# A change to a kernel

A Trainium2 kernel in Tile. Each change is traced through the code before it is run; then its result is given, and at the end why.

## The inputs

From the reference program:

~~~python
D_MODEL = 2048
BATCH = 1
SEQ = 256
DEPTH = 2
N_MIXERS = 2
N_GDN_LAYERS = (DEPTH + 1) // 2
N_DSA_LAYERS = DEPTH // 2
GDN_QK_HEADS = 16
GDN_V_HEADS = 32
GDN_DK = 128
GDN_DV = 128
GDN_CONV = 4
GDN_CHUNK = 64
GDN_QK_W = GDN_QK_HEADS * GDN_DK
GDN_V_W = GDN_V_HEADS * GDN_DV
GDN_IN_W = 2 * GDN_QK_W + 2 * GDN_V_W + 2 * GDN_V_HEADS
DSA_HEADS = 16
DSA_KV_HEADS = 4
DSA_GROUP = DSA_HEADS // DSA_KV_HEADS
DSA_DH = 128
IDX_HEADS = 16
IDX_DIM = 128
TOPK_MAX = 256
Q_BLOCK = 128
DSA_IN_W = DSA_HEADS * DSA_DH + 2 * DSA_KV_HEADS * DSA_DH + IDX_HEADS * IDX_DIM + IDX_DIM + IDX_HEADS
N_BUCKETS = 32
MAX_DISTANCE = 128
D_FF = 5120
FFN_CONV = 3
PLE_DIM = 256
DN_ALPHA = (2.0 * DEPTH) ** 0.25
DN_BETA = (8.0 * DEPTH) ** -0.25
LN_EPS = 1e-5
RMS_EPS = 1e-6
kernel_name = "hybrid_gdn_dsa_convglu_deepnorm"
~~~

The reference program's inputs, by name, type and shape:

~~~text
x: float32 [1, 256, 2048]
p: float32 [2, 1, 256, 256]
gdn_w_in: float32 [1, 2048, 12352]
gdn_conv_w: float32 [1, 4, 8192]
gdn_a_log: float32 [1, 32]
gdn_dt_bias: float32 [1, 32]
gdn_norm_g: float32 [1, 128]
gdn_w_o: float32 [1, 4096, 2048]
dsa_w_in: float32 [1, 2048, 5264]
dsa_kidx_ln_g: float32 [1, 128]
dsa_kidx_ln_b: float32 [1, 128]
dsa_w_o: float32 [1, 2048, 2048]
rel_bias: float32 [32, 16]
ln1_g: float32 [2, 2048]
ln1_b: float32 [2, 2048]
ffn_w_gate: float32 [2, 2048, 5120]
ffn_w_up: float32 [2, 2048, 5120]
ffn_conv_w: float32 [2, 3, 5120]
ffn_w_down: float32 [2, 5120, 2048]
ln2_g: float32 [2, 2048]
ln2_b: float32 [2, 2048]
ple_w_proj: float32 [2, 256, 2048]
ple_w_gate: float32 [2, 2048, 2048]
~~~

## The kernel

This version passes the check below. Parts that the changes do not touch are left out, as marked.

~~~python
import itertools
import math
from contextlib import ExitStack
import numpy as np
import concourse.bass as bass
from concourse import mybir
F32 = mybir.dt.float32
F32R = mybir.dt.float32r
I32 = mybir.dt.int32
AF = mybir.ActivationFunctionType
ALU = mybir.AluOpType
PSUM = bass.MemoryType.PSUM
DRAM = bass.MemoryType.DRAM
P = 128
S = 256
# ... lines 16 to 45 left out
    large = 16 + (np.log(f / np.float32(16)) / np.float32(math.log(8.0)) * np.float32(16)).astype(np.int32)
    b = np.where(d < 16, d, np.minimum(large, 31))
    return c, (np.arange(32)[:, None] == b[None, :]).astype(np.float32)
def bcast(ap, n, axis):
    dims = [list(x) for x in ap.ap]
    dims.insert(axis, [0, n])
    return bass.AP(tensor=ap.tensor, offset=ap.offset, ap=dims)
class Trunk:
    def __init__(self, nc, tc, ctx, t):
        self.low_last = False
        self.nc, self.tc, self.t = nc, tc, t
        pool = lambda **k: ctx.enter_context(tc.tile_pool(**k))
        self.const = pool(name="const", bufs=1)
        self.hl = pool(name="hl", bufs=3)
        self.xtp = pool(name="xtp", bufs=1)
# ... lines 61 to 67 stand in the diff
        cst = self.cst = self.cp.tile([P, C_CMIN - P], F32, tag="cst", name="cst")
        self.tri = cst[:, C_TRI - P:C_TRI - P + P]
        self.xinit = cst[:, C_XINIT - P:C_XINIT - P + 256]
        self.ones = cst[:, C_ONES - P:C_ONES - P + P]
        self.rep = cst[:, C_REP - P:C_REP - P + P]
# ... lines 73 to 84 stand in the diff
    def weights(self, src, rows, nk, *cols, own=None):
        key = (src.tensor.name, src.offset, rows, cols)
        if key in self.ready:
            return self.ready.pop(key)
        nc = self.nc
        shape = [P, nk, sum(n for _, n in cols)]
        raw = self.wp.tile(shape, F32, tag="raw", name="raw")
        o = 0
        for c0, n in cols:
            nc.sync.dma_start(out=raw[:, :, o:o + n],
                              in_=src[rows:rows + nk * P, c0:c0 + n].rearrange("(k p) n -> p k n", p=P))
            o += n
        hi, lo = own or (self.hl.tile(shape, F32R, tag=k, name=k) for k in ("hi", "lo"))
        with self.tc.high_priority(offset=W_AHEAD):
            act = nc.scalar.activation(hi, raw, AF.Copy)
            ins = nc.vector.tensor_tensor(lo, raw, hi.bitcast(F32), op=ALU.subtract)
        if self.first:
            for y, to in zip((act, ins), self.first):
                self.after(y, to)
            self.first = ()
        self.split_by = act, ins
        return hi, lo
    def early(self, *args, own=None):
        src, rows, nk, *cols = args
        self.ready[src.tensor.name, src.offset, rows, tuple(cols)] = self.weights(*args, own=own)
    def gemm_t_steps(self, src, c0, n, x, done, kt=KT):
        nc = self.nc
# ... lines 112 to 118 stand in the diff
                turns = ("lo", "hi") if k0 and self.low_last else ("hi", "lo")
                self.low_last = turns[1] == "lo"
                for part in turns:
                    stop = part == turns[1]
                    for k in range(nk):
                        last = stop and k0 + k == kt - 1
                        for (o, m), q in zip(nt, ps):
                            if part == "hi":
                                ins = nc.tensor.matmul(q[:m, :], hi[:, k, o:o + m],
                                                       x[:, k0 + k].rearrange("p a b -> p (a b)"),
                                                       start=k0 + k == 0, stop=last)
                            else:
                                ins = nc.tensor.matmul(q[:m, S:], lo[:, k, o:o + m], x[:, k0 + k, 0, :],
                                                       start=False, stop=last)
                        self.tail = self.recent = ins
                        if k == nk - 1 or (part == "hi" and k % 2):
                            next(self.inter, None)
                if k0 + nk < kt:
                    yield
            for (o, m), q in zip(nt, ps):
                done((c - c0 + o) // P, q[:m, :])
            yield
    def gemm_steps(self, src, c0, n, x, kt, done, also=(), end=1, held=None, pin=False):
# ... lines 142 to 148 stand in the diff
            last = group[-1] == starts[-1]
            parts = []
            for k0 in group:
                m = min(nk, kt - k0)
                hi, lo = self.weights(src, k0 * P, m, *cols)
                parts += [(k0 + k, hi[:, k, :], lo[:, k, :]) for k in range(m)]
            if last and held is not None:
                held()
            behind = self.last if last and (pin or held is not None) else None
            for halves in ((0,), (1,)) if last else (range(2),):
                for k, hi, lo in parts:
                    for a in halves:
                        xh, xl = (x(k)[:, j, a * P:(a + 1) * P] for j in range(2))
                        ins = nc.tensor.matmul(ps[a][:, :n], xh, hi, start=k == 0, stop=False)
                        if behind is not None:
                            self.after(ins, behind)
                        self.before = self.recent = nc.tensor.matmul(ps[a][:, :n], xl, hi, start=False, stop=False)
                    next(self.inter, None)
                for k, hi, lo in parts:
                    for a in halves:
                        self.last = self.recent = nc.tensor.matmul(ps[a][:, :n], x(k)[:, 0, a * P:(a + 1) * P], lo,
# ... lines 170 to 173 left out
            yield
    def parted(self, pool, name, n):
        a = self.big.tile([P, 32, 2, S], F32R, tag="big", name=name + "A")
        b = pool.tile([P, n - 32, 2, S], F32R, tag=name + "B", name=name + "B") if n > 32 else None
# ... lines 178 to 187 left out
    def fold(self, pool, out, ps):
        nc = self.nc
        m = ps.shape[0]
        t = pool.tile([P, S], F32, tag="fold", name="fold", bufs=2)
        nc.scalar.activation(t[:m], ps[:, S:], AF.Copy)
        nc.vector.tensor_tensor(out, ps[:, :S], t[:m], op=ALU.add)
    def split(self, hi, lo, src):
        return (self.nc.scalar.activation(hi, src, AF.Copy),
                self.nc.vector.tensor_tensor(lo, src, hi.bitcast(F32), op=ALU.subtract))
    def to_xT(self, xT, x, a, k0, to=None):
        ps = self.sp.tile([P, 4, P], F32, tag="sp", name="t_ps")
        for k in range(4):
            self.turned = self.nc.tensor.transpose(ps[:, k], x[:, k * P:(k + 1) * P], self.ident)
            if to is not None:
                self.after(self.turned, to)
        return self.split(xT[:, k0:k0 + 4, 0, a * P:(a + 1) * P], xT[:, k0:k0 + 4, 1, a * P:(a + 1) * P], ps)
    def rows(self, pool, src, n, tag, bufs=1, start=None):
        r = pool.tile([P, n], F32, tag=tag, name=tag, bufs=bufs)
        ins = self.nc.gpsimd.dma_start(out=r, in_=bass.AP(tensor=src.tensor, offset=src.offset, ap=[[0, P], [1, n]]))
        if start is not None:
            self.after(ins, start, sync=True)
        return r
    def residual(self, xb, ps, st):
        self.nc.vector.scalar_tensor_tensor(xb, xb, ALPHA, ps, op0=ALU.mult, op1=ALU.add)
# ... lines 212 to 218 left out
    def rsqrt(self, pool, z, n):
# ... lines 220 to 226 left out
        for _ in range(3):
# ... lines 228 to 231 left out
    def scale_of(self, pool, st, a):
# ... lines 233 to 241 left out
        for _ in range(3):
# ... lines 243 to 247 left out
    def layer_norm(self, pool, g, b, gb, copies):
        nc, x, xT = self.nc, self.x, self.xT
        (_, r0, nm0), (m1, r1, _) = self.scales
        with self.tc.high_priority():
            parts, lows, pieces = [], [], []
            for k0, n in ((0, 2), (2, 2), (4, 4), (8, 4), (12, 4)):
                x0 = x[:, 0, k0 * P:(k0 + n) * P]
                pieces.append(nc.scalar.activation(x0, x0, AF.Identity, scale=r0, bias=nm0))
            for k0 in range(0, KT, 2):
                n = 2 if k0 < 4 else 0 if k0 % 4 else 4
                if n:
                    x1 = x[:, 1, k0 * P:(k0 + n) * P]
                    ins = nc.vector.tensor_scalar(x1, x1, m1, r1, op0=ALU.subtract, op1=ALU.mult)
                    if k0 >= 4:
                        self.after(pieces[k0 // 4 + 1], parts[k0 // 4 - 1])
                        self.after(ins, lows[k0 // 4 - 1])
                ps = self.sp.tile([P, 2, S], F32, tag="bk" if k0 % 4 else "sp", name="n_ps")
                for k in range(2):
                    for a in range(2):
                        ins = nc.tensor.transpose(ps[:, k, a * P:(a + 1) * P],
                                                  x[:, a, (k0 + k) * P:(k0 + k + 1) * P], self.ident)
                        self.after(ins, self.last if k0 else self.before)
                xb = pool.tile([P, 2, S], F32, tag="xb", name="xb", bufs=2)
                for k in range(2):
                    gk, bk = gb[:, k0 + k:k0 + k + 1], gb[:, KT + k0 + k:KT + k0 + k + 1]
                    if k0 or not k:
                        ins = nc.scalar.activation(xb[:, k], ps[:, k], AF.Identity, scale=gk, bias=bk)
                        if k0 < 4 and not k:
                            self.after(copies[k0 // 2], ins)
                    else:
                        nc.vector.tensor_scalar(xb[:, k], ps[:, k], gk, bk, op0=ALU.mult, op1=ALU.add)
                parts.append(ins)
                for k in range(2) if not k0 else (slice(0, 2),):
                    hi, lo = (xT[:, k0:k0 + 2, j][:, k] for j in range(2))
                    nc.vector.tensor_copy(hi, xb[:, k])
                    low = nc.vector.tensor_tensor(lo, xb[:, k], hi.bitcast(F32), op=ALU.subtract)
                lows.append(low)
                if k0 == 2:
                    for y, to in zip(self.split_by, (ins, low)):
                        self.after(y, to)
        def affine(pool, nb, start, bufs=1):
# ... lines 289 to 296 left out
    def gdn_gates(self, pool, w, gk):
        nc, t = self.nc, self.t
        ab, dt, al, gr = w[:64, 0:S], w[:, 256:288], w[:, 288:320], w[:64, 320:448]
# ... lines 300 to 303 left out
        self.after(nc.scalar.activation(al, al, AF.Exp), self.halves[0])
        yield
        ps = self.sp.tile([P, 2, 64], F32, tag="sp", name="ab_ps")
# ... lines 307 to 312 left out
        nc.scalar.activation(e, e, AF.Exp, scale=-1.0)
# ... lines 314 to 325 left out
        nc.scalar.activation(self.beta, ps[:, :, 32:64], AF.Exp, scale=-1.0)
        nc.vector.tensor_scalar(self.beta, self.beta, 1.0, None, op0=ALU.add)
        nc.vector.reciprocal(self.beta, self.beta)
        self.gc = gk.tile([P, 2, 32], F32, tag="gc", name="gc")
        self.ngc = gk.tile([P, 2, 32], F32, tag="ngc", name="ngc")
        self.gout = gk.tile([P, 32], F32, tag="go", name="go")
        g64 = g.rearrange("p a h -> p (a h)")
        pc = self.sp.tile([P, 256], F32, tag="sp", name="gc_ps")
        nc.tensor.matmul(pc[:, 0:64], self.tri, g64, start=True, stop=True)
        nc.tensor.matmul(pc[:, 64:96], self.ones, g[:, 0], start=True, stop=True)
        nc.tensor.matmul(pc[:64, 128:256], g64, self.tri, start=True, stop=True)
        nc.vector.tensor_copy(self.gc.rearrange("p a h -> p (a h)"), pc[:, 0:64])
        nc.vector.tensor_scalar(self.ngc, self.gc, -1.0, None, op0=ALU.mult)
        nc.vector.tensor_tensor(self.gout, pc[:, 64:96], self.gc[:, 0], op=ALU.subtract)
        nc.vector.tensor_copy(gr, pc[:64, 128:256])
        self.grow = self.dr.tile([64, P], F32, tag="grow", name="grow", bufs=1)
        nc.gpsimd.dma_start(out=self.grow, in_=gr)
    def gdn(self, ahead):
        nc, tc, t = self.nc, self.tc, self.t
        oT = self.oT = self.big.tile([P, 32, 2, S], F32R, tag="big", name="oT")
        with tc.tile_pool(name="gk", bufs=1) as gk, tc.tile_pool(name="gw", bufs=1) as pool:
            cw = gk.tile([P, 4, 64], F32, tag="cw", name="cw")
            ng = gk.tile([P, 1], F32, tag="ng", name="ng")
            xs = [pool.tile([P, 4, S], F32, tag=k, name="x_in", bufs=2 if k == "qd" else 1)
                  for k in ("qd", "qd", "zs", "u")]
            w = pool.tile([P, 1024], F32, tag="L", name="gates")
            def load(nb):
                k0 = 4 * nb
                if not nb:
                    src, shape = t["gdn_w_in"], [P, 4, 256]
                    raw = self.wp.tile(shape, F32, tag="raw", name="raw")
                    tiles = [self.hl.tile(shape, F32R, tag=k, name=k) for k in ("hi", "lo")]
                    self.ready[src.tensor.name, src.offset, 0, ((2048, 256),)] = tiles
                for k in (0, 2):
                    nc.sync.dma_start(out=xs[nb][:, k:k + 2], in_=t["x_t"][:, k0 + k:k0 + k + 2])
                    if not nb:
                        nc.sync.dma_start(out=raw[:, k:k + 2], in_=src[k * P:(k + 2) * P, 2048:2304].rearrange(
                            "(k p) n -> p k n", p=P))
                for k in (0, 2):
                    hi, lo = (self.xT[:, k0 + k:k0 + k + 2, j] for j in range(2))
                    self.halves = self.split(hi, lo, xs[nb][:, k:k + 2])
                    if not nb:
                        self.split(*(x[:, k:k + 2] for x in tiles), raw[:, k:k + 2])
                later = {0: [(w[:, 256 + 32 * i:288 + 32 * i], bass.AP(tensor=t[k].tensor, offset=t[k].offset,
                                                                       ap=[[0, P], [1, 32]]))
                             for i, k in enumerate(("gdn_dt_bias", "gdn_a_log"))],
# ... lines 372 to 374 left out
                for out, src in later:
                    self.after(nc.gpsimd.dma_start(out=out, in_=src), self.halves[0], sync=True)
# ... lines 377 to 379 left out
    def gdn_groups(self, pool, gk, cw, ng, oT, load, gates, ahead):
# ... lines 381 to 384 left out
        LB = pool.tile([P, 2, 6, P], F32, tag="LB", name="LB")
        nc.gpsimd.memset(LB, 0.0)
        pair = lambda c, b: (0, 3, 5)[c] + b - c - 1
        pads = [pool.tile([P, 3 + S], F32, tag=f"pd{i}", name=f"pd{i}") for i in range(2)]
        for pd in pads:
            nc.gpsimd.memset(pd[:, 0:3], 0.0)
        h4 = range(4)
        pause = lambda n: itertools.repeat(None, n)
        five = lambda ap: ap.rearrange("p (j r) t -> p j r t", r=2)
        def conv(n0, out):
            def done(n, ps):
                pd = pads[n % 2]
                self.fold(pool, pd[:, 3:], ps)
                ac = pool.tile([P, S], F32, tag="ac", name="ac", bufs=2)
                w = cw[:, :, n0 + n]
                nc.scalar.activation(ac, pd[:, 3:], AF.Identity, scale=w[:, 3:4])
                for k in (2, 1, 0):
                    nc.vector.scalar_tensor_tensor(ac, pd[:, k:k + S], w[:, k:k + 1], ac, op0=ALU.mult, op1=ALU.add)
                o = out(n)
                block = lambda a: ac[:, a * P:(a + 1) * P].rearrange("p (b i) -> p b i", b=4)
                for o, c in zip(o, (block(0), block(1))) if isinstance(o, list) else ((o, ac),):
# ... lines 406 to 454 stand in the diff
                def tile(n):
                    if not n:
                        s[x] = pool.tile([P, 2, S], F32, tag=x, name=x)
                    return s[x][:, n]
                return tile
            steps = (self.gemm_t_steps(w_in, 2048 + 256 * g, 256, self.xT, conv(16 + 2 * g, out("k"))),
                     self.gemm_t_steps(w_in, 256 * g, 256, self.xT, conv(2 * g, out("q"))))
            if not g:
                for nb in range(4):
                    load(nb)
                    if nb:
                        next(steps[1])
                    self.first = self.halves
                    next(steps[0])
                next(steps[1])
                next(gates)
            for i, x in enumerate(steps):
                for j, _ in enumerate(x):
# ... lines 473 to 475 left out
        def gram(k, y, pin=True):
            p1 = self.sp.tile([P, 2, S], F32, tag="sp", name="g1_ps")
            p2 = self.sp.tile([P, 2, P], F32, tag="sp", name="g2_ps")
            for j in range(2):
                for ins in (nc.tensor.matmul(p1[:, j], k[:, j, 0:P], y[:, j], start=True, stop=True),
                            nc.tensor.matmul(p2[:, j], k[:, j, P:S], y[:, j, P:S], start=True, stop=True)):
                    if pin:
                        self.behind(ins)
            return p1, p2
        def sums(s):
            g = s["g"]
            small = lambda tag, *shape: pool.tile([P, *shape], F32, tag=tag, name=tag, bufs=2)
            ss, ik = small("ss", 4), small("ik", 4)
            s["gram"] = gram(s["k"], s["k"], g > 0)
            for a, ps in enumerate(s["gram"]):
                for h in range(2):
                    d = pool.tile([P, P], F32, tag="sqs", name="dg")
                    nc.vector.scalar_tensor_tensor(d, ps[:, h, 0:P], 1.0, self.ident, op0=ALU.mult, op1=ALU.mult,
                                                   accum_out=ss[:, 2 * h + a:2 * h + a + 1])
            yield
            c, x8 = s["c"], s["x8"] = small("c", 2, 2, 2), small("x8", 2, 8)
            nc.vector.tensor_scalar(ss, ss, 4 * RMS_EPS, None, op0=ALU.add)
            rk = self.rsqrt(pool, ss, 4)
            nc.vector.tensor_tensor(ik, rk, rk, op=ALU.mult)
            jar = lambda ap: bcast(ap.rearrange("p (j a) -> p a j", a=2), 2, 3)
            beta = self.beta[:, :, 4 * g:4 * g + 4].rearrange("p a (j r) -> p a j r", r=2)
            nc.vector.tensor_tensor(c, beta, jar(ik), op=ALU.mult)
            flat = lambda ap: ap.rearrange("p a j r -> p (a j r)")
            nc.vector.tensor_scalar(x8[:, 1], flat(c), -1.0, None, op0=ALU.mult)
# ... lines 505 to 530 stand in the diff
            for h in range(2):
                for a in range(2):
                    self.behind(nc.tensor.matmul(pss[:, 2 * h + a:][:, 0:1], s["sq"][:, h, a * P:(a + 1) * P],
                                                 self.ones[:, 0:1], start=True, stop=True))
            ps8 = self.sp.tile([P, 16, 4], F32, tag="sp", name="s8_ps")
            self.behind(nc.tensor.matmul(ps8.rearrange("p e h -> p (e h)"), self.rep, s["xm"].rearrange("p b e -> p (b e)"),
                                         start=True, stop=True))
            xh = pool.tile([P, 16, 4], F32, tag="xm", name="xh")
            nc.vector.tensor_tensor(xh, ps8, bcast(self.blk, 16, 1), op=ALU.mult)
            s8 = s["s8"] = pool.tile([P, 4, 2, 2], F32, tag="s8", name="s8", bufs=2)
            nc.vector.tensor_reduce(s8.rearrange("p b q a -> p (b q a)"), xh, axis=mybir.AxisListType.X, op=ALU.add)
# ... lines 542 to 551 stand in the diff
            nc.vector.tensor_tensor(five(s["qo"]), bcast(p1[:, :, P:S], 2, 2), five(s["qo"]), op=ALU.mult)
            yield from pause(3)
            nc.vector.tensor_tensor(five(s["n21"]), bcast(rr, 2, 2), five(s["n21"]), op=ALU.mult)
        def substitute(s):
            ld = s["ld"]
            xi = pool.tile([P, 8, 32], F32, tag="xi", name="xi")
            tmp = pool.tile([P, 8, 32], F32, tag="xt", name="xt")
            nc.gpsimd.tensor_copy(xi, self.xinit.rearrange("p (c j) -> p c j", c=8))
            for i in range(31):
                w, m = 31 - i, i // 4 + 1
                nc.gpsimd.tensor_tensor(tmp[:, :m, :w], bcast(ld[:, i + 1:, i], m, 1),
                                        xi[:, :m, i:i + 1].to_broadcast([P, m, w]), op=ALU.mult)
                nc.gpsimd.tensor_tensor(xi[:, :m, i + 1:], xi[:, :m, i + 1:], tmp[:, :m, :w], op=ALU.subtract)
            tt = s["tt"] = self.dr.tile([8, 4, 8, 4, 32], F32, tag="tt", name="tt")
            for e in range(4):
                nc.gpsimd.dma_start(out=tt[:, :, :, e].rearrange("q b c j -> (q b) c j"), in_=xi[32 * e:32 * e + 32])
        def inverses(s):
            for h in h4:
                nc.gpsimd.dma_start(out=pm[32 * h:32 * h + 32, :, :, 32 * h:32 * h + 32].rearrange("p a b j -> p (a b) j"),
# ... lines 571 to 577 stand in the diff
            steps = self.gemm_t_steps(w_in, 4096 + 512 * g, 512, self.xT,
                                      conv(32 + 4 * g, lambda n: [x[:, :, n] for x in v]))
            if not g:
                next(steps)
                next(gates, None)
# ... lines 583 to 591 stand in the diff
            self.go_(steps)
            def turn(a):
                vs = pool.tile([P, 4, P], F32, tag="vs", name="vs")
                ps = self.sp.tile([P, 4, P], F32, tag="bk" if a else "sp", name="v_ps")
                for b in range(4):
                    self.behind(nc.tensor.transpose(ps[:, b], v[a][:, b].rearrange("p h i -> p (h i)"), self.ident))
                for b in range(4):
                    nc.scalar.activation(vs[:, b], ps[:, b], AF.Identity, scale=s["s8"][:, b, 0, a:a + 1])
                s["vs"] = vs
            s["v1"], s["turn"] = v[1], turn
            return [lambda: turn(0)]
        def zgate(s, rest):
            zs = s["zs"] = pool.tile([P, 2, 512], F32, tag="zs", name="zs")
            def done(a, ps):
                nc.scalar.activation(zs[:, a], ps, AF.Tanh, scale=0.5)
                nc.vector.scalar_tensor_tensor(zs[:, a], zs[:, a], 1.0, ps, op0=ALU.add, op1=ALU.mult)
            for j, _ in enumerate(self.gemm_steps(w_in, 8192 + 512 * s["g"], 512, lambda k: self.xT[:, k], KT, done)):
                if rest:
                    rest.pop(0)()
        def solve(s):
            u = s["u"] = pool.tile([P, 2, 4, P], F32, tag="u", name="u")
            bank = lambda name: self.sp.tile([P, P], F32, tag="bk", name=name)
            for a in range(2):
                if a:
                    ps = self.sp.tile([P, 4, 4, 32], F32, tag="bk", name="x_ps")
                    for h in h4:
                        self.behind(nc.tensor.matmul(ps[:, :, h], u[:, 0, h],
                                                     s["n21"][:, h].rearrange("p (b i) -> p b i", b=4),
                                                     start=True, stop=True))
                    with self.tc.high_priority():
                        nc.vector.scalar_tensor_tensor(s["v1"], ps, -2.0, s["v1"], op0=ALU.mult, op1=ALU.add)
                    yield from pause(2)
                    s["turn"](1)
                    yield from pause(2)
                y = pool.tile([P, 4, P], F32, tag="y", name="ys", bufs=2)
                for b in range(4):
                    r = s["vs"][:, b]
                    if b:
                        ps = bank("l_ps")
                        for c in range(b):
                            self.behind(nc.tensor.matmul(ps, LB[:, a, pair(c, b)], y[:, c], start=not c, stop=c == b - 1))
# ... lines 633 to 636 left out
                        yield from pause(2)
                    ps = bank("y_ps")
                    self.behind(nc.tensor.matmul(ps, pm[:, a, b], r, start=True, stop=True))
# ... lines 640 to 644 left out
                    yield from pause(2)
                yield
        def outputs(s):
            g, u = s["g"], s["u"]
            ss = pool.tile([P, 2, 2, 2], F32, tag="oss", name="oss", bufs=2)
            f = pool.tile([P, 2, 2, 2], F32, tag="of", name="of", bufs=2)
            parts = []
            for a in range(2):
                ps = self.sp.tile([P, 4, P], F32, tag="bk", name="o_ps")
                for h in h4:
                    if a:
                        self.behind(nc.tensor.matmul(ps[:, h], s["qo"][:, h], u[:, 0, h], start=True, stop=False))
                    self.behind(nc.tensor.matmul(ps[:, h], s["qd"][:, a, h], u[:, a, h], start=not a, stop=True))
# ... lines 658 to 663 left out
                yield from pause(2)
            fa = self.rsqrt(pool, f.rearrange("p a j r -> p (a j r)"), 8)
            def gate(a):
                ot = pool.tile([P, 4, P], F32, tag="y", name="ot", bufs=2)
                for h in h4:
                    ins = nc.vector.scalar_tensor_tensor(ot[:, h], parts[a][:, h], fa[:, 4 * a + h:4 * a + h + 1],
                                                         s["zs"][:, a, h * P:(h + 1) * P], op0=ALU.mult, op1=ALU.mult)
                def turn():
                    ps = self.sp.tile([P, 4, P], F32, tag="bk", name="ot_ps")
                    for h in h4:
                        t = self.behind(nc.tensor.transpose(ps[:, h], ot[:, h], self.ident))
                        if not h:
                            self.after(t, ins, sync=True)
                    hi = oT[:, 4 * g:4 * g + 4, 0, a * P:(a + 1) * P]
                    lo = oT[:, 4 * g:4 * g + 4, 1, a * P:(a + 1) * P]
                    nc.scalar.activation(hi, ps, AF.Identity, scale=ng)
                    nc.vector.scalar_tensor_tensor(lo, ps, ng, hi.bitcast(F32), op0=ALU.mult, op1=ALU.subtract)
                return turn
            rest.extend([gate(a) for a in range(2)])
        def finish(s, n):
            steps = [itertools.chain(pause(0 if s["g"] else 4), solve(s), outputs(s))]
            if n is not None:
                steps.append(itertools.chain(pause(8), mixes(n)))
            while steps:
# ... lines 688 to 694 stand in the diff
        rest, s = [], keys(0)
        for g in range(8):
            turn = values(s)
            if g < 7:
                if not g:
                    zgate(s, [])
                    self.inter = itertools.chain(pause(3), mixes(s))
                n = keys(g + 1)
                flush()
                inverses(s)
                rest[:0] = turn + [lambda: None]
                self.inter = front(n)
                zgate(n, rest)
                flush()
            else:
                self.loose = True
                ahead(3, ())
                flush()
                self.loose = False
                rest.extend(turn)
                ahead(3, rest)
                inverses(s)
            if g < 7:
                substitute(n)
                self.inter = finish(s, n)
                s = n
        self.inter = finish(s, None)
        ahead(4, ())
        flush()
        ahead(3, ())
        for turn in rest:
            turn()
    BLOCKS = ((0, 512), (512, 512), (1024, 512), (1536, 512))
    def project_steps(self, src, h, kt, i, **how):
        c, n = self.BLOCKS[i]
        def done(a, ps):
            self.residual(self.x[:, a, c:c + n], ps, self.st[:, a, i])
# ... lines 732 to 734 left out
    def project(self, pool, src, h, kt, g, b, cols, prepare, lead, side=1, begun=None):
        nc, blocks = self.nc, self.BLOCKS
        self.st = pool.tile([P, 2, len(blocks), 6], F32, tag="st", name="st")
# ... lines 738 to 742 left out
        fetch, fill = prepare()
        for i in range(side, len(blocks) - 1):
            self.go_(steps(i))
        fetch()
# ... lines 747 to 749 left out
        last = steps(len(blocks) - 1, end=2, held=held)
        for _ in range(kt // 2 - 2):
# ... lines 752 to 754 left out
        late = self.split_by
        with self.tc.high_priority():
            copies = fill()[-2:]
        self.split_by = late
        return self.layer_norm(pool, g, b, gb, copies)
    def ffn(self, i, affine):
        nc, tc, t = self.nc, self.tc, self.t
        with tc.tile_pool(name="hp", bufs=1) as hp, tc.tile_pool(name="fp", bufs=1) as pool:
# ... lines 763 to 766 left out
            pads = [pool.tile([P, 2 + S], F32, tag=f"fpd{i}", name=f"fpd{i}") for i in range(2)]
            for pd in pads:
                nc.gpsimd.memset(pd[:, 0:2], 0.0)
            def gate(n, ps):
                pd = pads[n % 2]
                self.fold(pool, pd[:, 2:], ps)
                ac = gates[n] = pool.tile([P, S], F32, tag="fac", name="fac", bufs=3)
                nc.scalar.activation(ac, pd[:, 2:], AF.Identity, scale=cw[:, 2, n:n + 1])
                for k in (1, 0):
                    nc.vector.scalar_tensor_tensor(ac, pd[:, k:k + S], cw[:, k, n:n + 1], ac,
                                                   op0=ALU.mult, op1=ALU.add)
                self.mark = nc.scalar.activation(ac, ac, AF.Silu)
            def up(n, ps):
                h = pool.tile([P, S], F32, tag="fh", name="fh", bufs=2)
# ... lines 781 to 800 left out
    def prepare(self, i, pool):
# ... lines 802 to 807 left out
        pT = pool.tile([P, 2, 2, S], F32R, tag="pT", name="pT")
        self.split(pT[:, :, 0], pT[:, :, 1], pt)
        left = [0, 1, 2, 3]
        def fetch():
            for j in range(2):
                own = [self.xT[:, k:k + 2].rearrange("p k a s -> p k (a s)") for k in (8 + 4 * j, 10 + 4 * j)]
                self.early(t["ple_w_proj"][i], 0, 2, (left[j] * 512, 512), own=own)
        def fill():
            ins = []
            for _ in range(2):
                nb = left.pop(0)
                self.gemm(t["ple_w_proj"][i], nb * 512, 512, lambda k: pT[:, k], 2, lambda a, ps: ins.append(
                    nc.scalar.activation(pw[:, a, nb * 512:(nb + 1) * 512], ps, AF.Copy)), pin=True)
            return ins
        self.fill = fetch, fill
        return self.fill
    def ple(self, i, affine, xT=None, out=None):
        nc, tc, t, x = self.nc, self.tc, self.t, self.x
        rest = []
        def turn():
            if rest:
                rest.pop(0)()
        with tc.tile_pool(name="pp", bufs=1) as pool:
# ... lines 831 to 846 left out
            for j in range(7):
                for a, g in enumerate(steps[:2]):
# ... lines 849 to 857 left out
            for i, g in enumerate(steps[2:]):
                for j, _ in enumerate(g):
                    if 0 < j < 7:
                        turn()
# ... lines 862 to 867 left out
        return turn
    def distances(self, pool):
# ... lines 870 to 874 left out
        yield
        ps = self.sp.tile([16, NR], F32, tag="sp", name="f_ps")
        nc.tensor.matmul(ps, rb, oh, start=True, stop=True)
        fs = pool.tile([16, NR], F32, tag="xb", name="fs", bufs=2)
        nc.vector.tensor_copy(fs, ps)
        fd = self.dr.tile([16, NR], F32, tag="fd", name="fd", bufs=1)
        nc.gpsimd.dma_start(out=fd, in_=fs)
        R = 16 * NR
        fx = self.fx = self.dr.tile([P, R + 1], F32, tag="fx", name="fx", bufs=1)
        for o in range(0, R, R // 8):
            yield
            ins = nc.gpsimd.dma_start(out=fx[:, o:o + R // 8], in_=bass.AP(tensor=fd.tensor, offset=fd.offset + o,
                                                                           ap=[[0, P], [1, R // 8]]))
            self.after(ins, self.mark, sync=True)
    def dsa(self, pool, xT, oT, rest):
        nc, tc, t = self.nc, self.tc, self.t
        w_in = t["dsa_w_in"]
        span = (P, S)
# ... lines 893 to 896 left out
        kiT = pool.tile([P, S], F32, tag="kiT", name="kiT")
# ... lines 898 to 903 left out
        def keys():
# ... lines 905 to 912 left out
            for a in range(2):
                y = ki[:, a, :P]
                nc.vector.scalar_tensor_tensor(y, y, mv[:, a, 0:1], g, op0=ALU.subtract, op1=ALU.mult)
                nc.vector.scalar_tensor_tensor(y, y, r[:, a:a + 1], b, op0=ALU.mult, op1=ALU.add)
            nc.vector.tensor_scalar(wi, ki[:, :, P:], 1.0 / (4.0 * math.sqrt(128.0)), None, op0=ALU.mult)
        def turn():
# ... lines 919 to 924 left out
        def spaced(steps):
            for j, _ in enumerate(steps):
# ... lines 927 to 933 left out
        def index(h, ps):
            qi = pool.tile([P, S], F32, tag="qi", name="qi", bufs=2)
# ... lines 936 to 940 left out
        def score(h, qi):
            p2 = self.sp.tile([P, 3 * P], F32, tag="sp", name="sc_ps")
            parts = (p2[:, 0:P], p2[:, P:])
            for a in range(2):
                self.after(nc.tensor.matmul(parts[a], qi[:, a * P:(a + 1) * P], kiT[:, :span[a]],
                                            start=True, stop=True), self.tail)
            rl = pool.tile([P, 3 * P], F32, tag="rl", name="rl", bufs=2)
            self.mark = nc.scalar.activation(rl, p2, AF.Relu)
            for a, r in enumerate((rl[:, 0:P], rl[:, P:])):
# ... lines 950 to 956 left out
        for _ in range(2):
# ... lines 958 to 961 left out
        bias = [pool.tile([P, 16, span[a]], F32, tag=f"bias{a}", name=f"bias{a}") for a in range(2)]
        def scores(n, ps):
            index(n + 2, ps)
            if n < 8:
                a, h = n // 4, n % 4 * 4
                ins = nc.gpsimd.dma_start(out=bias[a][:, h:h + 4],
                                          in_=bass.AP(tensor=fx.tensor, offset=fx.offset + 255 - P * a + NR * h,
                                                      ap=[[R, P], [NR, 4], [1, span[a]]]))
                self.after(ins, self.mark, sync=True)
# ... lines 971 to 973 left out
        for _ in range(6):
            next(rows)
        turn()
# ... lines 977 to 981 left out
        for a in range(2):
# ... lines 983 to 991 left out
            for h in range(16):
                nc.gpsimd.tensor_tensor(bias[a][:, h], bias[a][:, h], sc[a], op=ALU.add)
        kT = pool.tile([P, 4, S], F32, tag="kT", name="kT")
        self.gemm_t(w_in, 2048, 512, xT, lambda n, ps: self.fold(pool, kT[:, n], ps))
        def attend(h, ps):
            j = h // 4
            q = pool.tile([P, S], F32, tag="qq", name="qq", bufs=2)
# ... lines 999 to 1005 left out
            for a in range(2):
                nc.vector.scalar_tensor_tensor(pr[:, sl[a]], lg[:, sl[a]], 128.0 ** -0.5, bias[a][:, h],
                                               op0=ALU.mult, op1=ALU.add)
                nc.vector.tensor_reduce(sm[:, a:a + 1], pr[:, sl[a]], axis=mybir.AxisListType.X, op=ALU.max, negate=True)
                nc.scalar.activation(pr[:, sl[a]], pr[:, sl[a]], AF.Exp, bias=sm[:, a:a + 1], accum_out=sm[:, 2 + a:3 + a])
# ... lines 1011 to 1014 left out
            def turn():
                tp = self.sp.tile([P, 3, P], F32, tag="bk", name="tp_ps")
                for m in range(3):
                    self.after(nc.tensor.transpose(tp[:, m], pr[:, m * P:(m + 1) * P], self.ident), self.tail)
                nc.scalar.activation(pT, tp, AF.Copy)
            def mix():
                po = self.sp.tile([P, S], F32, tag="bk", name="po_ps")
                vs = [v[:, a, j * P:(j + 1) * P] for a in range(2)]
                self.after(nc.tensor.matmul(po[:, 0:P], vs[0], pT[:, 0], start=True, stop=True), self.tail)
# ... lines 1024 to 1026 left out
            due.append([2, turn])
# ... lines 1028 to 1031 left out
    def run(self, out):
# ... lines 1033 to 1049 left out
        big = self.big.tile([P, 32, 2, S], F32R, tag="big", name="xT2")
# ... lines 1051 to 1067 left out
def kernel(**inputs):
    import concourse.bacc as bacc
    import concourse.tile as tile
    from concourse.bass_utils import run_bass_kernel_spmd
# ... lines 1072 to 1077 left out
    host["x_t"] = np.ascontiguousarray(host["x"].reshape(S, KT, P).transpose(2, 1, 0))
    host["conv_t"] = np.ascontiguousarray(host["gdn_conv_w"].reshape(4, 64, P).transpose(2, 0, 1))
    host["fconv_t"] = np.ascontiguousarray(host.pop("ffn_conv_w").reshape(2, 3, D_FF // P, P).transpose(0, 3, 1, 2))
    host["p_t"] = np.ascontiguousarray(host.pop("p").reshape(2, S, 2, P).transpose(0, 3, 2, 1))
    for n in ("ln1", "ln2"):
        host[f"{n}_t"] = np.ascontiguousarray(
            np.stack([host[f"{n}_{k}"].reshape(2, KT, P) for k in "gb"], 1).transpose(0, 3, 1, 2).reshape(2, P, 2 * KT))
# ... lines 1085 to 1089 left out
    out = nc.dram_tensor("out_0", (1, S, D), F32, kind="ExternalOutput").ap()
# ... lines 1091 to 1094 left out
~~~

## The check

Each version is built for the chip and then run in the instruction-level simulator with its race detector on. The run must end, and the outputs must be finite and agree with the reference within bounds. A version can fail by a data race, a semaphore race, a deadlock, NaN or inf, wrong values, a read of memory that it has not written, or a refusal by the build. The simulator fills memory that was never written with NaN and refuses most reads of bytes that still belong to an earlier tile. Tile gives a tile its slot at its first write; tiles of one tag take their slots in the order in which the code first writes them, while other ready work may be reordered; a deadlock over slots is found when the kernel is built.

## Change 1, to the kernel above

~~~diff
--- before.py
+++ after.py
@@ -61,7 +61,7 @@
         self.big = pool(name="big", bufs=1)
         self.cp = pool(name="cp", bufs=1, side="right")
         self.wp = pool(name="wp", bufs=4, side="right")
-        self.mm = pool(name="mm", bufs=4, space=PSUM)
+        self.mm = pool(name="mm", bufs=2, space=PSUM)
         self.sp = pool(name="sp", bufs=2, space=PSUM)
         self.dr = pool(name="dr", bufs=2, space=DRAM)
         self.ident = self.const.tile([P, P], F32, tag="ident", name="ident")
@@ -73,12 +73,15 @@
         self.blk = cst[:, C_BLK - P:C_BLK - P + 4]
         self.qmin = cst[:, C_QMIN - P:C_QMIN - P + P]
         self.xT = self.xtp.tile([P, KT, 2, S], F32R, tag="xT", name="xT")
-        self.loose = False
+        self.loose, self.turn = False, 0
         self.first, self.ready, self.inter = (), {}, iter(())
     def after(self, ins, to, sync=False):
         kind = mybir.DependencyClass.Sync if sync else mybir.DependencyClass.NoSync
         self.tc.add_manual_dep(ins.ins, to.ins.name, mybir.DependencyInfo(kind, mybir.DependencyReason.DATA),
                                reason="order")
+    def banks(self):
+        self.turn = 1 - self.turn
+        return [self.mm.tile([P, 512], F32, tag=f"mm{self.turn}", name="mm_ps") for _ in range(2)]
     def behind(self, ins):
         self.after(ins, self.tail if self.loose else self.recent)
         return ins
@@ -112,7 +115,7 @@
         for c in range(c0, c0 + n, 256):
             w = min(256, c0 + n - c)
             nt = [(o, min(P, w - o)) for o in range(0, w, P)]
-            ps = [self.mm.tile([P, 512], F32, tag="mm", name="mm_ps") for _ in nt]
+            ps = self.banks()[:len(nt)]
             nk = 1024 // w
             for k0 in range(0, kt, nk):
                 hi, lo = self.weights(src, k0 * P, nk, (c, w))
@@ -142,7 +145,7 @@
         nc = self.nc
         cols = ((c0, n), *also)
         n = sum(m for _, m in cols)
-        ps = [self.mm.tile([P, 512], F32, tag="mm", name="b_ps") for _ in range(2)]
+        ps = self.banks()
         nk = min(1 << (1024 // n).bit_length() - 1, kt)
         starts = list(range(0, kt, nk))
         for group in [[k0] for k0 in starts[:-end]] + [starts[-end:]]:
@@ -406,49 +409,55 @@
                     nc.scalar.activation(o, c, AF.Tanh, scale=0.5)
                     nc.vector.scalar_tensor_tensor(o, o, 1.0, c, op0=ALU.add, op1=ALU.mult)
             return done
+        def late(s, ins):
+            return self.behind(ins) if s["g"] else ins
+        def fetch(s):
+            dm = s["qd"] = pool.tile([P, 2, 4, P], F32, tag="qd", name="qd", bufs=2)
+            late(s, nc.sync.dma_start(out=dm, in_=bass.AP(tensor=self.grow.tensor, offset=self.grow.offset + 4 * s["g"] * P,
+                                                            ap=[[0, P], [32 * P, 2], [1, 4 * P]])))
+            yield from pause(4)
         def decays(s):
-            g = s["g"]
-            dm = s["qd"] = pool.tile([P, 2, 4, P], F32, tag="qd", name="qd", bufs=2)
-            nc.sync.dma_start(out=dm, in_=bass.AP(tensor=self.grow.tensor, offset=self.grow.offset + 4 * g * P,
-                                                    ap=[[0, P], [32 * P, 2], [1, 4 * P]]))
-            yield from pause(4)
+            g, dm = s["g"], s["qd"]
             L = s["L"] = pool.tile([P, 4, 2, P], F32, tag="L", name="L")
             for a in range(2):
                 for h in h4:
-                    ins = nc.scalar.activation(L[:, h, a], dm[:, a, h], AF.Relu,
-                                               bias=self.ngc[:, a, 4 * g + h:4 * g + h + 1])
-                    if g:
-                        self.behind(ins)
+                    late(s, nc.scalar.activation(L[:, h, a], dm[:, a, h], AF.Relu,
+                                                 bias=self.ngc[:, a, 4 * g + h:4 * g + h + 1]))
                 nc.scalar.activation(L[:, :, a], L[:, :, a], AF.Exp, scale=-1.0)
                 yield
         def causal(s):
             g, dm = s["g"], s["qd"]
             do = s["qo"] = pool.tile([P, 4, P], F32, tag="qo", name="qo", bufs=2)
             for h in h4:
-                nc.scalar.activation(do[:, h], dm[:, 1, h], AF.Exp, bias=self.gout[:, 4 * g + h:4 * g + h + 1])
+                late(s, nc.scalar.activation(do[:, h], dm[:, 1, h], AF.Exp, bias=self.gout[:, 4 * g + h:4 * g + h + 1]))
             yield
             n21 = s["n21"] = pool.tile([P, 4, P], F32, tag="n21", name="n21", bufs=2)
             nc.vector.tensor_tensor(five(n21), bcast(s["gram"][0][:, :, P:S], 2, 2), five(do), op=ALU.mult)
             for a in range(2):
                 for h in h4:
                     gc = self.gc[:, a, 4 * g + h:4 * g + h + 1]
-                    nc.vector.scalar_tensor_tensor(dm[:, a, h], dm[:, a, h], gc, self.qmin, op0=ALU.subtract, op1=ALU.min)
+                    late(s, nc.vector.scalar_tensor_tensor(dm[:, a, h], dm[:, a, h], gc, self.qmin,
+                                                           op0=ALU.subtract, op1=ALU.min))
                 nc.scalar.activation(dm[:, a], dm[:, a], AF.Exp)
                 yield
-            yield
+            if g:
+                pieces(s)
             gt = s["gt"] = pool.tile([P, 2, 4, P], F32, tag="gt", name="gt")
             for a, ps in enumerate(s["gram"]):
                 nc.vector.tensor_tensor(five(gt[:, a]), bcast(ps[:, :, 0:P], 2, 2), five(dm[:, a]), op=ALU.mult)
             yield
-            lo = s["lo"] = self.dr.tile([32, 2, 4, 6, 32], F32, tag="lb", name="lo")
-            for c in range(3):
-                nc.sync.dma_start(out=lo.rearrange("k a h n j -> k (a h) (n j)")[:, :, 32 * pair(c, c + 1):][:, :, :96 - 32 * c],
-                                  in_=gt[32 * c:32 * c + 32, :, :, 32 * c + 32:].rearrange("k a h i -> k (a h) i"))
             sq = s["sq"] = pool.tile([P, 2, S], F32, tag="y0", name="sq")
             nc.scalar.activation(sq, s["q"], AF.Square)
             xm = s["xm"] = pool.tile([P, 4, 16], F32, tag="xm", name="xm")
             nc.vector.tensor_tensor(xm, bcast(s["x8"].rearrange("p q e -> p (q e)"), 4, 1), bcast(self.blk, 16, 2),
                                     op=ALU.mult)
+            yield from pause(2)
+            lo = s["lo"] = self.dr.tile([32, 2, 4, 6, 32], F32, tag="lb", name="lo")
+            for c in range(3):
+                late(s, nc.sync.dma_start(
+                    out=lo.rearrange("k a h n j -> k (a h) (n j)")[:, :, 32 * pair(c, c + 1):][:, :, :96 - 32 * c],
+                    in_=gt[32 * c:32 * c + 32, :, :, 32 * c + 32:].rearrange("k a h i -> k (a h) i")))
+                yield
         def keys(g, rest=()):
             s = {"g": g}
             def out(x):
@@ -505,26 +514,28 @@
             sv = x8[:, 0].rearrange("p (a j r) -> p a j r", a=2, j=2)
             nc.vector.tensor_tensor(sv, beta, jar(rk), op=ALU.mult)
             nc.vector.tensor_scalar(x8[:, 0], x8[:, 0], 0.5, None, op0=ALU.mult)
+            yield
             rd = s["rd"] = self.dr.tile([2, P], F32, tag="rd", name="rd")
-            nc.sync.dma_start(out=rd.rearrange("j p -> p j"), in_=rk.rearrange("p (j a) -> p a j", a=2)[:, 1])
-            yield
+            late(s, nc.sync.dma_start(out=rd.rearrange("j p -> p j"), in_=rk.rearrange("p (j a) -> p a j", a=2)[:, 1]))
         def blocks(s):
             g, c, L = (s[x] for x in ("g", "c", "L"))
-            p1, p2 = s["gram"]
-            for a, ps in enumerate((p1, p2)):
+            for a, ps in enumerate(s["gram"]):
                 for h in h4:
                     nc.vector.scalar_tensor_tensor(L[:, h, a], ps[:, h // 2, 0:P], c[:, a, h // 2, h % 2:h % 2 + 1],
                                                    L[:, h, a], op0=ALU.mult, op1=ALU.mult)
                 yield
-            lt = self.dr.tile([8, 4, 32, 32], F32, tag="lt", name="lt")
+            yield
+            lt = s["lt"] = self.dr.tile([8, 4, 32, 32], F32, tag="lt", name="lt")
             for b in range(4):
-                nc.sync.dma_start(out=lt[:, b].rearrange("q i j -> i q j"),
-                                    in_=L[32 * b:32 * b + 32, :, :, 32 * b:32 * b + 32].rearrange("p h a j -> p (h a) j"))
+                late(s, nc.sync.dma_start(
+                    out=lt[:, b].rearrange("q i j -> i q j"),
+                    in_=L[32 * b:32 * b + 32, :, :, 32 * b:32 * b + 32].rearrange("p h a j -> p (h a) j")))
+            yield
+        def pieces(s):
             ld = s["ld"] = pool.tile([P, 32, 32], F32, tag="ld", name="ld")
             for e in h4:
-                nc.sync.dma_start(out=ld[32 * e:32 * e + 32], in_=bass.AP(tensor=lt.tensor, offset=lt.offset,
-                                                                          ap=[[1024, 32], [1, 1024]]))
-            yield
+                late(s, nc.sync.dma_start(out=ld[32 * e:32 * e + 32], in_=bass.AP(
+                    tensor=s["lt"].tensor, offset=s["lt"].offset, ap=[[1024, 32], [1, 1024]])))
         def mixes(s):
             q, k, dm = (s[x] for x in ("q", "k", "qd"))
             pss = self.sp.tile([P, 4], F32, tag="sp", name="ss_ps")
@@ -542,10 +553,11 @@
             wq = s["wq"] = pool.tile([P, 2, 2], F32, tag="wq", name="wq", bufs=2)
             nc.vector.tensor_scalar(wq.rearrange("p h a -> p (h a)"), pss, 4 * RMS_EPS, RMS_EPS * 128.0,
                                     op0=ALU.add, op1=ALU.mult)
+            yield from pause(3)
             rr = pool.tile([P, 2, P], F32, tag="y0", name="rr")
-            nc.sync.dma_start(out=rr, in_=bass.AP(tensor=s["rd"].tensor, offset=s["rd"].offset,
-                                                  ap=[[0, P], [P, 2], [1, P]]))
-            yield from pause(4)
+            self.behind(nc.sync.dma_start(out=rr, in_=bass.AP(tensor=s["rd"].tensor, offset=s["rd"].offset,
+                                                              ap=[[0, P], [P, 2], [1, P]])))
+            yield from pause(2)
             p1, p2 = gram(k, q)
             for a, ps in enumerate((p1, p2)):
                 nc.vector.tensor_tensor(five(dm[:, a]), bcast(ps[:, :, 0:P], 2, 2), five(dm[:, a]), op=ALU.mult)
@@ -571,7 +583,8 @@
                                     in_=s["tt"][2 * h:2 * h + 2].rearrange("a b c e j -> (c e) (a b) j"))
             for h in h4:
                 for a in range(2):
-                    nc.sync.dma_start(out=LB[32 * h:32 * h + 32, a, :, 32 * h:32 * h + 32], in_=s["lo"][:, a, h])
+                    self.behind(nc.sync.dma_start(out=LB[32 * h:32 * h + 32, a, :, 32 * h:32 * h + 32],
+                                                  in_=s["lo"][:, a, h]))
         def values(s):
             g = s["g"]
             v = [pool.tile([P, 4, 4, 32], F32, tag=f"v{a}", name="v", bufs=1 + a) for a in range(2)]
@@ -583,9 +596,10 @@
                 next(steps)
                 next(steps)
                 with self.tc.high_priority():
-                    for x in (decays, sums, blocks):
+                    for x in (fetch, decays, sums, blocks):
                         for _ in x(s):
                             pass
+                    pieces(s)
                 for _ in causal(s):
                     pass
                 substitute(s)
@@ -688,7 +702,7 @@
                 yield
                 steps = [x for x in steps if next(x, steps) is not steps]
         def front(s):
-            return itertools.chain(decays(s), sums(s), blocks(s), causal(s))
+            return itertools.chain(fetch(s), decays(s), sums(s), blocks(s), causal(s))
         def flush():
             for _ in self.inter:
                 pass
~~~

### Trace

1. Hunks in order.
 - `mm` pool: `bufs` 4 to 2.
 - `self.turn` and `banks()` are added: two PSUM tiles under tag `mm0` or `mm1`, alternating.
 - `gemm_t_steps` and `gemm_steps` take their banks from it.
 - `fetch` is split from `decays`; `late` pins instructions for g > 0.
 - `causal`: `pieces(s)` goes before `gt`; the `lo` stores move to the end, with more yields.
 - `sums`: the `rd` store moves past its second yield.
 - `blocks` keeps `s["lt"]`; the `ld` loads move to `pieces`.
 - `mixes`: `pause(3)`, the `rr` load, `pause(2)`, in place of the load and `pause(4)`.
 - `inverses`: the LB loads are pinned.
 - `values` and `front` call the new generators.

2. PSUM space. `mm0` and `mm1` have 2 slots of one 2 KiB bank each, so 4 banks. `sp` has tags `sp` and `bk` with 2 slots each, so 4. A `[P, 2, S]` fp32 tile is 2048 bytes, one bank. The total is 8 of 8. The printed lines write no further tag.

3. `self.banks()[:len(nt)]`: could a tile be made and never written? Printed `gemm_t` widths are 256, 512 or other multiples of 256, so `w` is 256 and `nt` has two entries. No printed call leaves one unused.

4. Alternation with two open generators. In `keys(0)`, trip nb=0 runs `next(steps[0])`, so k takes `mm1`. Trip nb=1 runs `next(steps[1])`, so q takes `mm0`. Each has only one 256-wide block, so neither asks again. Then `values(0)` takes `mm1`, which k's `fold` has read by then in code order. Its second block takes `mm0`, and zgate takes `mm1`. From there to g=7 the gemms are sequential, and each set of tiles reuses the one two gemms back. In `ple`, `steps[:2]` take the two tags and `steps[2:]` follow sequentially.

5. Can a third gemm start while an older one is half done? In `project`, `last` holds one tag, say `mm0`. `fill()` runs two gemms: `mm1`, then `mm0`. If it ran inside `held()`, the second would need banks that `last` still holds, and `behind` would put `last`'s final matmuls after it: a cycle. The body of `held` and the lines after the loop over `last` are left out. The printed `fill()[-2:]` stands after them. `prepare` stores `self.fill`, and `left` has four entries consumed two per call, so one call in each of two projects accounts for all four. That reading needs no fill inside `held`, but the printed lines do not settle it. The cycle stays a risk rather than a finding. The `rows` generator in `dsa` is likewise partly hidden.

6. `fetch` and `decays`. `s["qd"]` is assigned at the first `next`, and `decays(s)` reads it only when its body starts, after `fetch` is exhausted in the chain. For g=0, `values` runs `fetch` first in its tuple. `qd` has 2 slots: `fetch(n)` runs in `zgate(n)`, after `flush()` emitted `outputs` of the group before s. The slot it takes has no unemitted reader.

7. `late` on a DMA: `behind` adds a NoSync edge to `self.recent`, a matmul already emitted. Could this close a ring? That matmul depends only on earlier weights, x and banks, never on the new DMA. In g=7, `inverses` runs with `loose` False behind a matmul of `ahead(3, rest)`; that matmul comes before `solve(7)` in code and does not read its output. Data waits are separate edges of Tile's own, so a NoSync edge removes none.

8. `lt`, `ld`. `blocks` writes `s["lt"]` with four DMAs, b=0..3, `[8, 32, 32]` each, covering `[8, 4, 32, 32]`. `pieces` reads 32 x 1024 elements, the same 32768. For g > 0 it runs in `causal`, after `blocks` in `front`; for g=0 directly after the tuple, before `substitute(s)`. Both sides are tile accesses in DRAM, so the read waits for the writes' completion semaphores; the Trainium skill's DMA page says queue order alone would not do that. `ld` has one slot, whose old reader `substitute(s)` was emitted earlier and does not depend on the new load.

9. `lo`. c=0 writes pairs 0..2 (96 columns), c=1 pairs 3..4 (64), c=2 pair 5 (32): 192 = 6 x 32, full. `inverses` reads it one iteration later, after `flush()`; for g=0 `causal` is drained in `values`. `gt` is still the current tile at the stores.

10. Small tags. `y0`: `sq` is written in `causal` and read by the `pss` matmuls; `rr` is created afterwards, so its slot wait has its readers emitted. `rr` is read before the flush, and the next `sq` comes in `zgate`. `xm` then `xh` keep their order. `rd` is written in `sums` with `rk` still live and read in `mixes`.

11. Held `sp` banks. `s["gram"]` holds both `sp` slots from `sums` until `gt`. Is another `sp` tile created in between? `turn(0)` makes `v_ps` under `sp`. `front` reaches gram on its 7th next (4 in `fetch`, 2 in `decays`). In zgate nk=2, and the printed line gives 2 nexts per group, so `turn(0)`, popped after step 0, comes first unless four or more hidden ones stand there; this count is unchanged. Later pops use `bk`. The longer tail comes after gram's last reader, `gt`, for the final five yields, so it holds nothing more; the one extra yield in `blocks` meets no `sp` request.

12. `k` and `q` have one slot each. Is the `mixes` gram emitted before `keys(g+1)` writes a new `k`? For g=0: `pause(3)`, then 3+2 yields, so gram falls on the 9th next. One 256-wide block has 4 chunks x 3 nexts = 12 before `done`. 9 < 12, so gram comes first. For later groups it falls at about 14, and `values` supplies 24. `n21` times `rr` follows three nexts later and reads neither.

13. Slot L: `w` ("gates", 1024) then `L` `[4,2,128]` = 1024; `fetch` reads `grow`, not `w`, and no request moves ahead. Operands are unchanged; the new split DMAs are the same patterns as before.

14. Weighing. No printed line gives a failure. The riskiest new access is the bank pair of a third gemm opened while two tags are held; in printed code the `banks()` flip together with the sequential order after `keys(0)` closes it. Only the hidden `held` or `rows` could turn it into a slot deadlock. The forecast is a pass.

Verdict before the run: it passes the check (chance of passing: 75 in 100).

### Result

The version deadlocked.

~~~text
DeadlockException: Deadlock detected!
Tile zs_1254 (needed by I-1504, InstActivation from kernel.py::620) is waiting for a slot of tag 'zs' (without tag= or offset=, a tile's tag is its name) of pool 'gw' (bufs=1); all of that tag's slots are held by zs_844.
Tile mm_ps_1738 (needed by I-1746, InstMatmult from kernel.py::130) is waiting for a slot of tag 'mm1' of pool 'mm' (bufs=2); all of that tag's slots are held by mm_ps_1255, mm_ps_1256.
Tile hi_1845 (needed by I-1847, InstActivation from kernel.py::102) is waiting for a slot of tag 'hi' (without tag= or offset=, a tile's tag is its name) of pool 'hl' (bufs=3); all of that tag's slots are held by hi_1742, hi_1782, hi_1817.
Tile raw_1998 (needed by I-1999, InstDMACopy from kernel.py::97) is waiting for a slot of tag 'raw' (without tag= or offset=, a tile's tag is its name) of pool 'wp' (bufs=4); all of that tag's slots are held by raw_1843, raw_1901, raw_1935, raw_1964.
Tile xi_3490 (needed by I-3492, InstTensorCopy from kernel.py::571) is waiting for a slot of tag 'xi' (without tag= or offset=, a tile's tag is its name) of pool 'gw' (bufs=1); all of that tag's slots are held by xi_2502.
If the tiles on a line above must be live at the same time, raise bufs= for their tag or give some of them another tag.
  line 1105, in kernel: with tile.TileContext(nc) as tc, ExitStack() as ctx:
~~~

## Trying a fix

`zs_1254` belongs to `zgate(1)`; its Tanh waits for the one `zs` slot, held by `zs_844` until `gate` in `outputs(0)` reads it. So `mm_ps_1255` and `mm_ps_1256`, the banks of `zgate(1)`, keep `mm1`. `values(1)` takes `mm0` for its first block, and its second, `mm_ps_1738`, must take `mm1`. `outputs(0)` comes later, since `solve(0)` alone outlasts the 24 nexts of `values(1)`, and is pinned behind that block: a ring. The strict flip in `banks` set it off; one tag of four slots let later blocks reuse the free pair. The `hi`, `raw` and `xi` lines follow. A repair must skip a held tag: in `banks`, this also covers open gemms in `project` and `dsa`, and needs no second `zs` slot.

~~~diff
--- before.py
+++ after.py
@@ -74,5 +74,5 @@
         self.qmin = cst[:, C_QMIN - P:C_QMIN - P + P]
         self.xT = self.xtp.tile([P, KT, 2, S], F32R, tag="xT", name="xT")
-        self.loose, self.turn = False, 0
+        self.loose, self.turn, self.taken = False, 0, set()
         self.first, self.ready, self.inter = (), {}, iter(())
     def after(self, ins, to, sync=False):
@@ -80,7 +80,9 @@
         self.tc.add_manual_dep(ins.ins, to.ins.name, mybir.DependencyInfo(kind, mybir.DependencyReason.DATA),
                                reason="order")
-    def banks(self):
-        self.turn = 1 - self.turn
-        return [self.mm.tile([P, 512], F32, tag=f"mm{self.turn}", name="mm_ps") for _ in range(2)]
+    def banks(self, n=2):
+        if 1 - self.turn not in self.taken or self.turn in self.taken:
+            self.turn = 1 - self.turn
+        self.taken.add(self.turn)
+        return [self.mm.tile([P, 512], F32, tag=f"mm{self.turn}", name="mm_ps") for _ in range(n)]
     def behind(self, ins):
         self.after(ins, self.tail if self.loose else self.recent)
@@ -116,5 +118,5 @@
             w = min(256, c0 + n - c)
             nt = [(o, min(P, w - o)) for o in range(0, w, P)]
-            ps = self.banks()[:len(nt)]
+            ps, mine = self.banks(len(nt)), self.turn
             nk = 1024 // w
             for k0 in range(0, kt, nk):
@@ -141,4 +143,5 @@
             for (o, m), q in zip(nt, ps):
                 done((c - c0 + o) // P, q[:m, :])
+            self.taken.discard(mine)
             yield
     def gemm_steps(self, src, c0, n, x, kt, done, also=(), end=1, held=None, pin=False):
@@ -146,5 +149,5 @@
         cols = ((c0, n), *also)
         n = sum(m for _, m in cols)
-        ps = self.banks()
+        ps, mine = self.banks(), self.turn
         nk = min(1 << (1024 // n).bit_length() - 1, kt)
         starts = list(range(0, kt, nk))
@@ -175,4 +178,6 @@
                 if last:
                     done(a, ps[a][:, :n])
+            if last:
+                self.taken.discard(mine)
             yield
     def parted(self, pool, name, n):
@@ -623,4 +628,7 @@
                 if rest:
                     rest.pop(0)()
+            if s["g"]:
+                kept.append(self.turn)
+                self.taken.add(self.turn)
         def solve(s):
             u = s["u"] = pool.tile([P, 2, 4, P], F32, tag="u", name="u")
@@ -695,4 +703,6 @@
                 return turn
             rest.extend([gate(a) for a in range(2)])
+            while kept:
+                self.taken.discard(kept.pop())
         def finish(s, n):
             steps = [itertools.chain(pause(0 if s["g"] else 4), solve(s), outputs(s))]
@@ -707,5 +717,5 @@
             for _ in self.inter:
                 pass
-        rest, s = [], keys(0)
+        rest, kept, s = [], [], keys(0)
         for g in range(8):
             turn = values(s)
~~~

From `zgate(1)` on, its tag stays taken until `outputs(0)` has emitted both gates, so both blocks of `values(1)` and any `keys(2)` block before that use the other tag, whose banks are freed by `fold`. PSUM stays at 8 banks and SBUF is unchanged. The risk is a second ring among the moved yields and pinned loads, or a left-out caller that abandons a generator. A pass is likelier than not. Chance of passing: 77 in 100.

The patched version passed the check.

The run confirms that skipping a held tag breaks the ring; the patched version was not run on a chip. The patch cures the fault. It gives up alternation while `zgate`'s tag is held: blocks then share one pair, and each waits for the evacuation of the block before. The single tag of four slots avoids this ring too, so "must skip a held tag" was too strict. Cover for `project`, `dsa` and `ahead` rests on left-out lines, and no run tested those hunks alone.

## Why change 1 failed

The rule is the one under "The check": a tile takes its slot at its first write, and tiles of one tag are first written in code order. So a pair that fills its tag holds up every later request of that tag until it is evacuated, and if the evacuation waits on code that itself waits on such a request, the build finds a deadlock. The one-slot wait on `zs` already stands in the passing kernel; four banks under a single tag protected it, because any free bank could serve the next block.

On a chip. The build stops while the instructions are being ordered, so no program exists and nothing reaches a chip.

The trace in hindsight. Step 4 went wrong: "each set of tiles reuses the one two gemms back". `for c in range(c0, c0 + n, 256)` calls `banks()` twice inside `values`, so the second block reuses the pair of the gemm just before, `zgate`. Whichever tag `zgate` has, this holds.

It was also assumed that banks are free once `done` is emitted. No step visited `zs`, a one-slot tag that `done` must write and that `outputs` of the previous group still reads.

Step 5 asked the right question, whether a gemm can start while an older pair is held, but looked for it in `project`. Step 7 named banks among the things `self.recent` depends on, yet took them as harmless. Step 14 then rested on the same false closure.

Step 4's parity is off too: its sequence gives `zgate(1)` `mm0`, while the message shows `mm1`, so likely one more `banks()` call happens before it. The patched version does not rest on that parity, since it skips whichever tag is held. Step 11's margin is off by one: with two printed nexts and four hidden ones, `turn(0)` still comes before the 7th next, so it would take five hidden ones.

To carry over. When one PSUM tag is divided into alternating tags, count the `banks()` calls themselves: one per block of up to 256 columns in `gemm_t_steps`, one per gemm in `gemm_steps`. For each held pair, follow its evacuation to the SBUF slot that it writes and that slot's last reader, then check whether that reader waits, through its data or a pin, on matmuls that need a slot of the same tag.
